# A change to a kernel

A Trainium2 kernel in Tile for eight cores. Each change is traced through the code before it is run; then its result is given, and at the end why.

## The inputs

From the reference program:

~~~python
D_MODEL = 2048
BATCH = 1
SEQ = 256
DEPTH = 4
N_MIXERS = 3
EPS = 1e-6
BLOCK = 128
NEG_INF = -1e30
N_BUCKETS = 32
MAX_DISTANCE = 128
N_BIAS_HEADS = 32
MEM_LEN = 256
MEM_HEADS = 4
MEM_HEAD_DIM = 256
MEM_WIDTH = MEM_HEADS * MEM_HEAD_DIM
SELF_WIDTH = D_MODEL
BRANCH_WIDTH = SELF_WIDTH + MEM_WIDTH
A_HEADS = 16
A_Q_LORA = 1536
A_KV_LORA = 512
A_NOPE = 128
A_ROPE = 64
A_V = 128
ROPE_THETA = 10000.0
A_IN = A_Q_LORA + A_KV_LORA + A_ROPE + MEM_WIDTH + BRANCH_WIDTH
B_HEADS = N_BIAS_HEADS
B_KV_HEADS = 4
B_HEAD_DIM = 64
IDX_HEADS = 16
IDX_DIM = 64
IDX_TOPK_MAX = 256
B_IN = (B_HEADS * B_HEAD_DIM + 2 * B_KV_HEADS * B_HEAD_DIM + IDX_HEADS * IDX_DIM
        + IDX_DIM + IDX_HEADS + MEM_WIDTH + BRANCH_WIDTH)
C_HEADS = N_BIAS_HEADS
C_KV_HEADS = 4
C_HEAD_DIM = 64
WINDOW = 128
C_IN = C_HEADS * C_HEAD_DIM + 2 * C_KV_HEADS * C_HEAD_DIM + MEM_WIDTH + BRANCH_WIDTH
N_A = (DEPTH + 2) // 3
N_B = (DEPTH + 1) // 3
N_C = DEPTH // 3
def setup_float32(seed: int = 0) -> dict:
    key = jax.random.key(0)
    ks = jax.random.split(key, 16)
    nrm = jax.random.normal
    f32 = jnp.float32
    return {
        "x": nrm(ks[0], (BATCH, SEQ, D_MODEL), f32),
        "mem": nrm(ks[1], (BATCH, MEM_LEN, D_MODEL), f32),
        "norm_in": 1.0 + 0.02 * nrm(ks[2], (DEPTH, D_MODEL), f32),
        "final_norm": 1.0 + 0.02 * nrm(ks[3], (D_MODEL,), f32),
        "mem_norm": 1.0 + 0.02 * nrm(ks[4], (D_MODEL,), f32),
        "rel_bias": 0.2 * nrm(ks[5], (N_BUCKETS, N_BIAS_HEADS), f32),
        "w_in_a": nrm(ks[6], (N_A, D_MODEL, A_IN), f32) * D_MODEL ** -0.5,
        "a_q_norm": 1.0 + 0.02 * nrm(ks[7], (N_A, A_Q_LORA), f32),
        "w_uq": nrm(ks[8], (N_A, A_Q_LORA, A_HEADS * (A_NOPE + A_ROPE)), f32) * A_Q_LORA ** -0.5,
        "a_kv_norm": 1.0 + 0.02 * nrm(ks[9], (N_A, A_KV_LORA), f32),
        "w_ukv": nrm(ks[10], (N_A, A_KV_LORA, A_HEADS * (A_NOPE + A_V)), f32) * A_KV_LORA ** -0.5,
        "w_in_b": nrm(ks[11], (N_B, D_MODEL, B_IN), f32) * D_MODEL ** -0.5,
        "w_in_c": nrm(ks[12], (N_C, D_MODEL, C_IN), f32) * D_MODEL ** -0.5,
        "c_sinks": nrm(ks[13], (N_C, C_HEADS), f32),
        "w_mem_kv": nrm(ks[14], (DEPTH, D_MODEL, 2 * MEM_WIDTH), f32) * D_MODEL ** -0.5,
        "w_out": nrm(ks[15], (DEPTH, BRANCH_WIDTH, D_MODEL), f32) * BRANCH_WIDTH ** -0.5,
    }
def setup_float32(seed=0):
    import zlib
    import numpy as np
    out = dict(_drawn_inputs(seed))
    spreads = {}
    factors = {'norm_in': 3.601,
     'final_norm': 2.943,
     'mem_norm': 8.0,
     'a_q_norm': 8.0,
     'a_kv_norm': 8.0,
     'c_sinks': 5.247}
    for name, (base, spread) in spreads.items():
        noise = np.random.default_rng([zlib.crc32(name.encode()), seed]).standard_normal(out[name].shape)
        drawn = base * np.exp(spread * noise) if base else spread * noise
        out[name] = __import__('jax').numpy.asarray(drawn.astype(out[name].dtype))
    for name, factor in factors.items():
        out[name] = (out[name] * factor).astype(out[name].dtype)
    return out
def setup_inputs():
    return {k: jnp.asarray(v).astype(jnp.bfloat16) for k, v in setup_float32(0).items()}
~~~

## The kernel

This version passes the check below. Parts that the changes do not touch are left out, as marked.

~~~python
import math
import numpy as np
import ml_dtypes
import concourse.bass as bass
from concourse import mybir
ACT = mybir.ActivationFunctionType
ALU = mybir.AluOpType
AX = mybir.AxisListType
F32 = mybir.dt.float32
F16 = mybir.dt.float16
# ... lines 11 to 16 stand in the diff
    return {}
def _bucket(rel):
    n = np.maximum(rel, 0)
# ... lines 20 to 67 left out
def kernel(tc, ins, outs):
    from contextlib import ExitStack
    with ExitStack() as es:
        _Kernel(tc, ins, outs, es).build()
class _Kernel:
    def __init__(self, tc, ins, outs, es):
        self.tc, self.nc, self.ins, self.outs = tc, tc.nc, ins, outs
        p = lambda name, bufs=1, **kw: es.enter_context(tc.tile_pool(name=name, bufs=bufs, **kw))
        self.cp = p("const")
        self.wp = p("wts")
        self.ap = p("act")
        self.sp = p("small")
# ... lines 80 to 88 stand in the diff
        return self.sp.tile(shape, dt, name=tag, tag=tag, bufs=bufs)
    def load_const(self, name, arr):
        nc = self.nc
        dt = {"float32": F32, "float16": F16, "bfloat16": BF}[arr.dtype.name]
        d = nc.inline_tensor(arr, name=f"cst_{name}")
# ... lines 94 to 104 stand in the diff
        n = len(ks) * len(xs)
        i = 0
        for k in ks:
            for x in xs:
                self.mm(out, w(k), x(k), i == 0, i == n - 1)
                i += 1
    def split(self, t, hi, lo):
        self.nc.scalar.copy(hi, t)
        self.nc.vector.tensor_tensor(lo, t, hi, ALU.subtract)
    def rstd_col(self, u, n):
        nc = self.nc
        l = self.s([128, 4], F32, "rs_l")
        r = self.s([128, 4], F32, "rs_r")
        z = self.s([128, 4], F32, "rs_z")
        o = self.s([128, 4], F32, "rs_o", bufs=6)
        nc.scalar.activation(l[:, :n], u, ACT.Ln)
        nc.scalar.activation(r[:, :n], l[:, :n], ACT.Exp, scale=-0.5)
        nc.vector.tensor_tensor(z[:, :n], r[:, :n], r[:, :n], ALU.mult)
        nc.vector.tensor_tensor(z[:, :n], z[:, :n], u, ALU.mult)
        nc.vector.tensor_scalar(z[:, :n], z[:, :n], -0.5, 1.5, ALU.mult, ALU.add)
        nc.vector.tensor_tensor(o[:, :n], r[:, :n], z[:, :n], ALU.mult)
        return o
    def bcast(self, col, tag, bufs=1):
        nc = self.nc
        d = self.s([128, 256], F32, "bc_d")
        for b in range(2):
            nc.vector.tensor_scalar(d[:, 128 * b:128 * b + 128], self.identf[:], col[:, b:b + 1], None, ALU.mult)
        ps = self.acc()
        self.mm(ps[:, :256], self.onesf[:], d[:], True, True)
        o = self.s([128, 256], F32, tag, bufs=bufs)
        nc.scalar.copy(o[:], ps[:, :256])
        return o
    def build(self):
        nc, tc, ins = self.nc, self.tc, self.ins
        self.pid = pid = nc.sync.partition_id()
        self.vpid = vpid = nc.vector.partition_id()
# ... lines 141 to 167 stand in the diff
        nc.vector.memset(self.onesf[:], 1.0)
        gps = self.trp(BF)
        nc.tensor.transpose(gps[:, :128], grow[:], self.identb[:])
        gt = self.cp.tile([128, 128], F32, name="gt")
        nc.vector.tensor_copy(gt[:], gps[:, :128])
        self.gown = gown = self.cp.tile([128, 6, 2], F32, name="gown")
        for n, base in enumerate((32, 48, 64, 80, 96, 112)):
            nc.vector.tensor_copy(gown[:, n, :], gt[:, bass.ds(vpid * 2 + base, 2)])
        self.xT, rx = self.load_T(xraw, gt, 0, "x")
        self.xr = self.s([128, 2, 256], F32, "xr", bufs=2)
        for j in range(2):
            ps = self.trp(BF)
            for b in range(2):
# ... lines 181 to 187 stand in the diff
        self.layer_b(1)
        self.layer_c(2)
        self.layer_a(3, 1, None)
        self.finish()
    def setup_mem(self):
        nc = self.nc
        self.memT, rm = self.load_T(self.mraw, self.gt, 16, "m")
        self.mcol = rm[1]
        self.MB = self.bcast(self.mcol, "MB")
    def setup_rest(self):
        nc, cst = self.nc, self.cst
        for n in ("swa", "swp", "onehot", "selu", "repu", "pick"):
            setattr(self, n, self.load_const(n, cst[n]))
        d = nc.inline_tensor(cst["cmask"], name="cst_cmask")
        self.cmask = self.cp.tile([32, 256], F32, name="c_cmask")
# ... lines 203 to 209 stand in the diff
            ps = self.acc()
            self.mm(ps[:, :384], rbb[:, h, :], self.onehot[:], True, True)
            nc.vector.tensor_copy(rrow[:, h, :], ps[:, :384])
        scr = self.dp.tile([128 * 1536], BF, name="scr_bias")
        nc.sync.dma_start(out=scr[:].rearrange("(p f) -> p f", p=128), in_=rrow[:].rearrange("p h f -> p (h f)"))
        self.TT = self.cp.tile([128, 4, 256], BF, name="TT")
# ... lines 216 to 218 left out
        self.BM = self.cp.tile([128, 4, 256], BF, name="BM")
        for h in range(4):
            nc.vector.tensor_tensor(self.BM[:, h, :], self.TT[:, h, :], self.swa[:], ALU.add)
        snk = self.cp.tile([128, 4], BF, name="snk")
        nc.sync.dma_start(out=snk[:], in_=self.ins["c_sinks"][0:1, bass.ds(self.pid * 4, 4)].to_broadcast([128, 4]))
        self.sink = self.cp.tile([128, 4], F32, name="sink")
        nc.vector.tensor_copy(self.sink[:], snk[:])
    def load_T(self, raw, gt, gbase, nm):
        nc = self.nc
        u = self.s([128, 2], F32, "u_" + nm)
# ... lines 229 to 268 stand in the diff
            self.setup_mem()
        wk, wv = self.load_memw(i)
# ... lines 271 to 277 stand in the diff
        with tc.collective(replica_groups=G, shared_outs=[mka[:]], sems=1, stream="mem") as cc:
            (r,) = cc.sems
            inc = cc.remote_dma_broadcast_einops(mka[:], mk[:], remote_sem=r, repeat="R p l t -> S p R l t")
            cc.wait_inc(r, inc, acquire=[mka[:]])
        mkp = self.s([128, 2, nl, 256], F16, "mkp", bufs=1)
# ... lines 283 to 293 stand in the diff
        for b in range(2):
            self.evac_col(ps[:, 128 * b:128 * b + 128], self.mcol[:, b:b + 1], [mv[:, l, b, :] for l in range(nv)])
        return mkp, mv
# ... lines 297 to 300 left out
    def evac(self, ps, B, dst, nl, scale=1.0):
        nc = self.nc
        if nl == 1:
            nc.vector.scalar_tensor_tensor(dst[:, 0, :], ps, scale, B, ALU.mult, ALU.mult)
        else:
            t = self.s([128, 256], F32, "tmp", bufs=8)
            nc.vector.scalar_tensor_tensor(t[:], ps, scale, B, ALU.mult, ALU.mult)
            self.split(t[:], dst[:, 0, :], dst[:, 1, :])
    def evac_col(self, ps, col, dsts):
        nc = self.nc
        nc.scalar.activation(dsts[0], ps, ACT.Copy, scale=col)
        if len(dsts) > 1:
            nc.vector.scalar_tensor_tensor(dsts[1], ps, col, dsts[0], ALU.mult, ALU.subtract)
    def gates(self, wg, xs):
        nc = self.nc
# ... lines 316 to 326 stand in the diff
            nc.vector.tensor_tensor(sg[:], t[:], e[:], ALU.mult)
            out[j] = sg
        return out
    def softmax_pt(self, S, nk, scale, nl, sink=None):
        nc = self.nc
        m = self.s([128, 1], F32, "sm_m", bufs=4)
        nm = self.s([128, 1], F32, "sm_nm", bufs=4)
# ... lines 334 to 395 left out
    def mem_attn(self, mqp, mkp, mv, sg, ysend, nlq, nlv):
        probs = []
        for b in range(2):
            S = self.att()
            ops = [(0, 0)] + ([(1, 0), (0, 1)] if nlq > 1 else [])
            n = 0
            for sl in range(2):
                for (lq, lk) in ops:
                    self.mm(S[:, :256], mqp[:, sl, lq, 128 * b:128 * b + 128], mkp[:, sl, lk, :], n == 0, n == 2 * len(ops) - 1)
# ... lines 405 to 414 stand in the diff
            for n, j in enumerate((2, 0, 1)):
                inc = cc.remote_dma_broadcast_einops(ya[:, :, j], ysend[j][:], remote_sem=cc.sems[n], repeat="R p l t -> S p R l t")
                cc.wait_inc(cc.sems[n], inc, acquire=[ya[:, :, j]])
        pss = [self.acc(), self.acc()]
# ... lines 419 to 455 stand in the diff
        for b in range(2):
            for m in range(2):
                self.mm(ps[:, b:b + 1], sq[m][:, 128 * b:128 * b + 128], self.onesf[:, 0:1], m == 0, m == 1)
        o = self.s([128, 2], F32, "ssc")
        nc.vector.tensor_copy(o[:], ps[:, 0:2])
        return o
    def layer_a(self, i, j, win):
        nc, tc, ins = self.nc, self.tc, self.ins
        two = i == 0
        nl = 2 if two else 1
        xs = self.xT[:nl]
        wcq, wmq, wkr, wg = win or self.load_win_a(j)
        cqs = self.s([128, 3, nl, 256], F16, "cqs", bufs=1)
# ... lines 469 to 481 stand in the diff
            inc = cc.remote_dma_broadcast_einops(cqa[:, :, 0:2], cqs[:, 0:2], remote_sem=cc.sems[0], repeat="R p m l t -> S p R m l t")
            inc1 = cc.remote_dma_broadcast_einops(ssa[:], ssc[:], remote_sem=cc.sems[1], repeat="R p b -> S p R b")
            inc2 = cc.remote_dma_broadcast_einops(cqa[:, :, 2], cqs[:, 2], remote_sem=cc.sems[2], repeat="R p l t -> S p R l t")
            cc.wait_inc(cc.sems[0], inc, acquire=[cqa[:, :, 0:2]])
# ... lines 486 to 497 stand in the diff
            nc.vector.scalar_tensor_tensor(up[:, n, :], up[:, n, :], 1.0 / d, ue[:], ALU.mult, ALU.add)
        rc = self.rstd_col(up[:].rearrange("p a b -> p (a b)"), 4)
# ... lines 500 to 539 stand in the diff
        for h in range(2):
            t = self.s([128, nl, 256], F16, f"krp{h}", bufs=1)
            nc.vector.memset(t[:], 0.0)
            nc.vector.tensor_copy(t[64 * h:64 * h + 64], kr[64 * h:64 * h + 64])
            krp.append(t)
        ysend = [self.s([128, nl, 256], F16, f"ys{q}", bufs=1) for q in range(3)]
        mqp = self.s([128, 2, nl, 256], F16, "mqp", bufs=1)
        nc.vector.tensor_copy(mqp[:], cqa[:, bass.ds(self.pairbase(), 2), 2])
        self.mem_attn(mqp, mkp, mv, sg, ysend, nl, nl)
        ops = [(0, 0)] + ([(1, 0), (0, 1)] if two else [])
        for h in range(2):
            probs = []
            for b in range(2):
                nk = 128 * (b + 1)
                S = self.att()
                n = 0
                for (a, kk) in ((qn[h], kn[h]), (qr, krp[h])):
                    for (lq, lk) in ops:
                        self.mm(S[:, :nk], a[:, lq, 128 * b:128 * b + 128], kk[:, lk, :nk], n == 0, False)
                        n += 1
# ... lines 560 to 571 stand in the diff
        hl = self.s([128, 2, 256], F16, "ro_hl")
        nc.vector.tensor_tensor(t[:], ps, B[:], ALU.mult)
        self.split(t[:], hl[:, 0, :], hl[:, 1, :])
        r = self.acc()
        for l in range(2):
            self.mm(r[:, :256], self.rot[:], hl[:, l, :], l == 0, l == 1)
        a = self.s([128, 256], F32, "tmp", bufs=8)
        nc.vector.tensor_tensor(t[:], t[:], self.cosT[:], ALU.mult)
        nc.vector.tensor_tensor(a[:], r[:, :256], self.sinT[:], ALU.mult)
        nc.vector.tensor_tensor(t[:], t[:], a[:], ALU.add)
        if nl == 1:
            nc.scalar.copy(dst[:, 0, :], t[:])
        else:
            self.split(t[:], dst[:, 0, :], dst[:, 1, :])
# ... lines 586 to 594 stand in the diff
            cc.wait_inc(cc.sems[0], inc, acquire=[mqa[:]])
        mqp = self.s([128, 2, nl, 256], F16, "mqp", bufs=1)
        nc.vector.tensor_copy(mqp[:], mqa[:, bass.ds(self.pairbase(), 2)])
        return mqp
    def q_proj(self, wq, xs, nl):
# ... lines 600 to 615 stand in the diff
                for b in range(2):
                    nk = 128 * (b + 1)
                    S = self.att()
                    for n, (lq, lk) in enumerate(ops):
                        self.mm(S[:, :nk], q[m][:, lq, 128 * b:128 * b + 128], kp[par][:, lk, :nk], n == 0, False)
                    bs = biases(h, b)
                    for n, t in enumerate(bs):
                        self.mm(S[:, :nk], self.identb[:], t, False, n == len(bs) - 1)
# ... lines 624 to 627 left out
    def pad_v(self):
        nc = self.nc
        vp = [self.s([128, 2, 128], F16, f"vp{p}", bufs=1) for p in range(2)]
        for p in range(2):
            nc.vector.memset(vp[p][:], 0.0)
        return vp
    def layer_b(self, i):
        nc, tc, ins = self.nc, self.tc, self.ins
        w = ins["w_in_b"][0]
        p = self.pid
        grp = p // 2
        r = lambda ap: ap.rearrange("(a p) f -> p a f", p=128)
        xs2 = self.xT
# ... lines 641 to 657 stand in the diff
        nc.scalar.copy(vw(0), psv)
        nc.vector.tensor_tensor(vw(1), psv, vw(0), ALU.subtract)
        iqr = self.ap.tile([128, 8, 2, 32], F16, name="iqr")
        with tc.collective(replica_groups=G, shared_outs=[iqr[:]], sems=1) as cc:
            inc = cc.remote_dma_broadcast_einops(iqr[:], iqs[:], remote_sem=cc.sems[0], rearrange="R p S l u -> S p R l u")
            cc.wait_inc(cc.sems[0], inc, acquire=[iqr[:]])
# ... lines 664 to 670 stand in the diff
        vp = self.pad_v()
        iw = self.s([128, 2, 16], F32, "iw", bufs=1)
# ... lines 673 to 688 stand in the diff
        ikp = [self.s([128, 2, 256], F16, "qn") for q in range(2)]
        kp = [self.s([128, 2, 256], F16, f"krp{q}", bufs=1) for q in range(2)]
        for t in ikp + kp:
            nc.gpsimd.memset(t[:], 0.0)
        psl = ps[:].rearrange("p (l t) -> p l t", l=2)
        nc.vector.tensor_copy(ikp[0][0:64], kk[0:64])
        nc.vector.tensor_copy(ikp[1][64:128], psl[64:128])
        nc.vector.tensor_copy(kp[0][0:64], psl[0:64])
        nc.vector.tensor_copy(kp[1][64:128], kk[64:128])
        ps = self.acc()
# ... lines 699 to 718 left out
        ps = self.acc()
        self.mm(ps[0:32, :256], self.selu[:], ac[:], True, True)
        sc = self.s([32, 256], F32, "tmp", bufs=8)
        wk = self.s([32, 256], F32, "tmp", bufs=8)
# ... lines 723 to 725 left out
        for n in range(8):
            m8 = self.s([32, 8], F32, "m8")
            nc.vector.max(m8[:], cur[:])
            if n < 7:
                nc.vector.match_replace(wk[:], m8[:], cur[:], -3.0e38)
                cur = wk
        nc.vector.tensor_scalar(wk[:], sc[:], m8[:, 7:8], NEG, ALU.is_lt, ALU.mult)
        ms = self.s([32, 256], BF, "msend", bufs=1)
        nc.vector.tensor_tensor(ms[:], wk[:], self.cmask[:], ALU.add)
        mask = self.ap.tile([128, 2, 256], BF, name="mask")
        with tc.collective(replica_groups=G, shared_outs=[mask[:]], sems=1) as cc:
            inc = cc.remote_dma_broadcast_einops(mask[:], ms[:], remote_sem=cc.sems[0], repeat="R (b t) k -> S (R t) b k", sizes={"b": 2})
            cc.wait_inc(cc.sems[0], inc, acquire=[mask[:]])
# ... lines 739 to 745 stand in the diff
        TT = self.TT
        self.gqa(q, kp, vp, lambda h, b: [TT[:, h, 128 - 128 * b:256], mask[:, b, 0:128 + 128 * b]], sg, ysend, 2, None)
        self.out_proj(i, ysend, 1, wo, 1, 3)
    def layer_c(self, i):
        nc, tc, ins = self.nc, self.tc, self.ins
        w = ins["w_in_c"][0]
        p = self.pid
        grp = p // 2
# ... lines 754 to 785 stand in the diff
        BM = self.BM
        self.gqa(q, kp, vp, lambda h, b: [BM[:, h, 128 - 128 * b:256]], sg, ysend, 1, lambda h: self.sink[:, h:h + 1])
# ... lines 788 to 793 stand in the diff
            o = self.ap.tile([128, 2048], BF, name=f"ofin{b}", tag=("mT", "mka")[b])
            for g in range(4):
                ps = self.trp(F16)
                for k in range(4):
                    nc.tensor.transpose(ps[:, 128 * k:128 * k + 128], x(4 * g + k)[:, 128 * b:128 * b + 128], self.identh[:])
                if g % 2:
                    nc.scalar.activation(o[:, 512 * g:512 * g + 512], ps[:], ACT.Copy, scale=self.rcol[:, b:b + 1])
# ... lines 801 to 803 left out
~~~

## The check

Each version is built for the chip and then run in the instruction-level simulator with its race detector on. The run must end, and the outputs must be finite and agree with the reference within bounds. A version can fail by a data race, a semaphore race, a deadlock, NaN or inf, wrong values, a read of memory that it has not written, or a refusal by the build. The simulator fills memory that was never written with NaN and refuses most reads of bytes that still belong to an earlier tile. Tile gives a tile its slot at its first write; tiles of one tag take their slots in the order in which the code first writes them, while other ready work may be reordered; a deadlock over slots is found when the kernel is built.

## Change 1, to the kernel above

~~~diff
--- before.py
+++ after.py
@@ -11,6 +11,7 @@
 BF = mybir.dt.bfloat16
 G = [list(range(8))]
 NEG = -1e30
+NUNITS = 19
 EPS = 1e-6
 C = 8
 def input_shard_spec():
@@ -80,9 +81,9 @@
         self.ps = es.enter_context(tc.psum_pool(name="psum", bufs=1))
         self.dp = es.enter_context(tc.tile_pool(name="dram", bufs=1, space=bass.MemoryType.DRAM))
     def acc(self):
-        return self.ps.tile([128, 512], F32, name="acc", tag="acc", bufs=4)
+        return self.ps.tile([128, 512], F32, name="acc", tag="acc", bufs=3)
     def att(self):
-        return self.ps.tile([128, 512], F32, name="att", tag="att", bufs=2)
+        return self.ps.tile([128, 512], F32, name="att", tag="att", bufs=3)
     def trp(self, dt=F16):
         return self.ps.tile([128, 512], dt, name="trp", tag="trp", bufs=2)
     def s(self, shape, dt, tag, bufs=2):
@@ -94,11 +95,18 @@
         t = self.cp.tile(list(arr.shape), dt, name=f"c_{name}")
         nc.sync.dma_start(out=t[:], in_=d[:, :])
         return t
-    def wload(self, src, rows, cols, tag, bufs=1):
+    def unit(self, shape, name):
+        return self.wp.tile(shape, BF, name=name, tag="unit", bufs=NUNITS)
+    def wload(self, src, rows, cols, name, per=None):
         n = rows // 128
-        t = self.wp.tile([128, n, cols], BF, name=tag, tag=tag, bufs=bufs)
-        self.nc.sync.dma_start(out=t[:], in_=src.rearrange("(a p) f -> p a f", p=128))
-        return t
+        per = per or max(1, min(n, 2048 // cols))
+        us = []
+        for k0 in range(0, n, per):
+            m = min(per, n - k0)
+            t = self.unit([128, m, cols], name)
+            self.nc.sync.dma_start(out=t[:], in_=src[128 * k0:128 * (k0 + m), :].rearrange("(a p) f -> p a f", p=128))
+            us.append(t)
+        return lambda k: us[k // per][:, k % per, :]
     def mm(self, out, l, r, start, stop):
         self.nc.tensor.matmul(out, lhsT=l, rhs=r, start=start, stop=stop, skip_group_check=True)
     def proj(self, out, w, xs, ks):
@@ -141,27 +149,27 @@
         x_in, mem_in = ins["x"], ins["mem"]
         cst = _consts()
         self.identb = self.load_const("identb", cst["identb"])
-        xraw = self.wp.tile([128, 2, 2048], BF, name="xraw", tag="w_out")
-        for b in range(2):
-            nc.sync.dma_start(out=xraw[:, b, :], in_=x_in[0, 128 * b:128 * b + 128, :])
         grow = self.cp.tile([128, 128], BF, name="grow")
         rr = lambda ap: ap.rearrange("(a p) -> a p", p=128)
-        nc.sync.dma_start(out=grow[0:16, :], in_=rr(ins["norm_in"][0, :]))
-        nc.sync.dma_start(out=grow[16:32, :], in_=rr(ins["mem_norm"][:]))
+        nc.scalar.dma_start(out=grow[0:16, :], in_=rr(ins["norm_in"][0, :]))
+        nc.scalar.dma_start(out=grow[16:32, :], in_=rr(ins["mem_norm"][:]))
         for j in range(2):
             o = 32 + 16 * j
-            nc.sync.dma_start(out=grow[o:o + 12, :], in_=rr(ins["a_q_norm"][j, :]))
-            nc.sync.dma_start(out=grow[o + 12:o + 16, :], in_=rr(ins["a_kv_norm"][j, :]))
+            nc.scalar.dma_start(out=grow[o:o + 12, :], in_=rr(ins["a_q_norm"][j, :]))
+            nc.scalar.dma_start(out=grow[o + 12:o + 16, :], in_=rr(ins["a_kv_norm"][j, :]))
         for i in range(1, 4):
-            nc.sync.dma_start(out=grow[48 + 16 * i:64 + 16 * i, :], in_=rr(ins["norm_in"][i, :]))
-        nc.sync.dma_start(out=grow[112:128, :], in_=rr(ins["final_norm"][:]))
+            nc.scalar.dma_start(out=grow[48 + 16 * i:64 + 16 * i, :], in_=rr(ins["norm_in"][i, :]))
+        nc.scalar.dma_start(out=grow[112:128, :], in_=rr(ins["final_norm"][:]))
+        xraw = [self.unit([128, 2048], "xraw") for b in range(2)]
+        for b in range(2):
+            nc.sync.dma_start(out=xraw[b][:], in_=x_in[0, 128 * b:128 * b + 128, :])
         self.identf = self.load_const("identf", cst["identf"])
         wcq0 = self.load_win_a(0)
         xown = self.ap.tile([128, 2, 256], BF, name="xown")
         nc.sync.dma_start(out=xown[:], in_=x_in[0, :, bass.ds(pid * 256, 256)].rearrange("(b p) f -> p b f", p=128))
-        mraw = self.wp.tile([128, 2, 2048], BF, name="mraw", tag="w_uq")
-        for b in range(2):
-            nc.sync.dma_start(out=mraw[:, b, :], in_=mem_in[0, 128 * b:128 * b + 128, :])
+        mraw = [self.unit([128, 2048], "mraw") for b in range(2)]
+        for b in range(2):
+            nc.sync.dma_start(out=mraw[b][:], in_=mem_in[0, 128 * b:128 * b + 128, :])
         for n in ("identh", "tri", "cosT", "sinT", "rot"):
             setattr(self, n, self.load_const(n, cst[n]))
         self.onesf = self.cp.tile([128, 128], F32, name="onesf")
@@ -181,7 +189,8 @@
                 nc.tensor.transpose(ps[:, 128 * b:128 * b + 128], xown[:, b, 128 * j:128 * j + 128], self.identb[:])
             nc.vector.tensor_copy(self.xr[:, j, :], ps[:, :256])
         self.u, self.rcol = rx
-        self.RB = self.bcast(self.rcol, "RB")
+        self._rb = self.bcast(self.rcol, "RB")
+        self.xorder = list(range(16))
         self.memT = None
         self.mraw, self.gt, self.cst = mraw, gt, cst
         self.layer_a(0, 0, wcq0)
@@ -203,7 +212,7 @@
         nc.sync.dma_start(out=self.cmask[:], in_=d[bass.ds(self.pid * 32, 32), :])
         rb = self.cp.tile([32, 4], BF, name="rb")
         nc.sync.dma_start(out=rb[:], in_=self.ins["rel_bias"][:, bass.ds(self.pid * 4, 4)])
-        rrow = self.wp.tile([128, 4, 384], BF, name="rrow", tag="w_qr")
+        rrow = self.unit([128, 4, 384], "rrow")
         rbb = self.cp.tile([32, 4, 128], BF, name="rbb")
         for h in range(4):
             nc.vector.tensor_copy(rbb[:, h, :], rb[:, h:h + 1].to_broadcast([32, 128]))
@@ -229,40 +238,48 @@
         hl = self.ap.tile([128, 16, 2, 256], F16, name=nm + "T", tag="xa" if nm == "x" else "mT")
         hi, lo = hl[:, :, 0, :], hl[:, :, 1, :]
         for b in range(2):
-            nc.scalar.activation(hl[:, 0:4].rearrange("p a l t -> p (a l t)"), raw[:, b, :], ACT.Square, accum_out=u[:, b:b + 1])
+            nc.scalar.activation(hl[:, 0:4].rearrange("p a l t -> p (a l t)"), raw[b][:], ACT.Square, accum_out=u[:, b:b + 1])
         nc.vector.tensor_scalar(u[:], u[:], 1.0 / 2048, EPS, ALU.mult, ALU.add)
         for kd in range(16):
             ps = self.trp(BF)
             for b in range(2):
-                nc.tensor.transpose(ps[:, 128 * b:128 * b + 128], raw[:, b, 128 * kd:128 * kd + 128], self.identb[:])
+                nc.tensor.transpose(ps[:, 128 * b:128 * b + 128], raw[b][:, 128 * kd:128 * kd + 128], self.identb[:])
             g = gt[:, gbase + kd:gbase + kd + 1]
             nc.scalar.activation(hi[:, kd, :], ps[:, :256], ACT.Copy, scale=g)
             nc.vector.scalar_tensor_tensor(lo[:, kd, :], ps[:, :256], g, hi[:, kd, :], ALU.mult, ALU.subtract)
         rcol = self.rstd_col(u[:], 2)
         return ((lambda k, hi=hi: hi[:, k, :]), (lambda k, lo=lo: lo[:, k, :])), (u, rcol)
+    def dup(self, t):
+        self.nc.gpsimd.tensor_copy(t[:, :, 64:128], t[:, :, 0:64])
     def load_win_a(self, j):
         w = self.ins["w_in_a"]
         p = self.pid
-        cq = self.wload(w[j, :, bass.ds(p * 256, 256)], 2048, 256, "w_a256")
+        cq = self.wload(w[j, :, bass.ds(p * 256, 256)], 2048, 256, "w_cq")
         mq = self.wload(w[j, :, bass.ds(p * 128 + 2112, 128)], 2048, 128, "w_mq")
-        kr = self.wp.tile([128, 16, 128], BF, name="w_128", tag="w_128")
-        for d in range(2):
-            self.nc.sync.dma_start(out=kr[:, :, 64 * d:64 * d + 64], in_=w[j, :, 2048:2112].rearrange("(a p) f -> p a f", p=128))
+        kr = self.unit([128, 16, 128], "w_kr")
+        self.nc.sync.dma_start(out=kr[:, :, 0:64], in_=w[j, :, 2048:2112].rearrange("(a p) f -> p a f", p=128))
+        self.dup(kr)
         g = self.load_gate(w[j], 3136)
         return cq, mq, kr, g
     def load_gate(self, w, off):
-        g = self.wp.tile([128, 16, 384], BF, name="w_gate", tag="w_gate")
-        r = lambda ap: ap.rearrange("(a p) f -> p a f", p=128)
-        self.nc.sync.dma_start(out=g[:, :, 0:256], in_=r(w[:, bass.ds(self.pid * 256 + off, 256)]))
-        self.nc.sync.dma_start(out=g[:, :, 256:384], in_=r(w[:, bass.ds(self.pid * 128 + off + 2048, 128)]))
-        return g
+        gm = self.wload(w[:, bass.ds(self.pid * 128 + off + 2048, 128)], 2048, 128, "w_gm")
+        gs = self.wload(w[:, bass.ds(self.pid * 256 + off, 256)], 2048, 256, "w_gs")
+        return [lambda k: gs(k)[:, 0:128], lambda k: gs(k)[:, 128:256], gm]
     def load_memw(self, i):
         w = self.ins["w_mem_kv"]
         mk = self.wload(w[i, :, bass.ds(self.pid * 128, 128)], 2048, 128, "w_mk")
         mv = self.wload(w[i, :, bass.ds(self.pid * 128 + 1024, 128)], 2048, 128, "w_mv")
         return mk, mv
     def load_wout(self, i):
-        return self.wload(self.ins["w_out"][i, :, bass.ds(self.pid * 256, 256)], 3072, 256, "w_out")
+        w = self.ins["w_out"][i, :, bass.ds(self.pid * 256, 256)]
+        us = {}
+        for j in (2, 0, 1):
+            t = self.unit([128, 8, 256], "w_out")
+            src = w[2048:3072, :].rearrange("(a p) f -> p a f", p=128) if j == 2 else \
+                w[0:2048, :].rearrange("(a j p) f -> j p a f", p=128, j=2)[j]
+            self.nc.sync.dma_start(out=t[:], in_=src)
+            us[j] = t
+        return us
     def memkv(self, i, two, hl):
         nc, tc = self.nc, self.tc
         if self.memT is None:
@@ -271,7 +288,7 @@
         xs = self.memT if two else self.memT[:1]
         nl = 2 if hl else 1
         ps = self.acc()
-        self.proj(ps[:, :256], lambda k: wk[:, k, :], xs, range(16))
+        self.proj(ps[:, :256], wk, xs, range(16))
         mk = self.s([128, nl, 256], F16, "mk", bufs=1)
         self.evac(ps[:, :256], self.MB[:], mk, nl)
         mka = self.ap.tile([128, 8, nl, 256], F16, name=f"mka{i}", tag="mka", bufs=1)
@@ -283,11 +300,10 @@
         nc.vector.tensor_copy(mkp[:], mka[:, bass.ds(self.pairbase(), 2), :, :])
         ps = self.acc()
         for b in range(2):
-            self.proj(ps[:, 128 * b:128 * b + 128], lambda k, b=b: None, [], [])
             n = 0
             for k in range(16):
                 for x in xs:
-                    self.mm(ps[:, 128 * b:128 * b + 128], x(k)[:, 128 * b:128 * b + 128], wv[:, k, :], n == 0, n == 16 * len(xs) - 1)
+                    self.mm(ps[:, 128 * b:128 * b + 128], x(k)[:, 128 * b:128 * b + 128], wv(k), n == 0, n == 16 * len(xs) - 1)
                     n += 1
         nv = 2 if two else 1
         mv = self.s([128, nv, 2, 128], F16, "mv")
@@ -316,11 +332,11 @@
         out = {}
         for j in (2, 0, 1):
             ps = self.acc()
-            self.proj(ps[:, :256], lambda k: wg[:, k, 128 * j:128 * j + 128], xs, range(16))
+            self.proj(ps[:, :256], wg[j], xs, self.xorder)
             t = self.s([128, 256], F32, "tmp", bufs=8)
             e = self.s([128, 256], F32, "tmp", bufs=8)
             sg = self.s([128, 256], F32, f"sg{j}", bufs=1)
-            nc.vector.tensor_tensor(t[:], ps[:, :256], self.RB[:], ALU.mult)
+            nc.vector.tensor_tensor(t[:], ps[:, :256], self.norm()[:], ALU.mult)
             nc.scalar.activation(e[:], t[:], ACT.Exp, scale=-1.0)
             nc.vector.tensor_scalar(e[:], e[:], 1.0, 3.0e38, ALU.add, ALU.min)
             nc.vector.reciprocal(e[:], e[:])
@@ -405,10 +421,10 @@
                     n += 1
             probs.append(self.softmax_pt(S[:, :256], 256, 1.0 / 16, nlv))
         pts = self.transpose_p(probs, False)
-        O = self.att()
+        O = self.acc()
         self.pv(O[:, :256], [lambda kb, l=l: mv[:, l, kb, :] for l in range(nlv)], pts, False, True, True)
         self.out_y(O[:, :256], sg[2], ysend, 2, nlv)
-    def out_proj(self, i, ysend, nl, wo, nlx, gidx, last=False):
+    def out_proj(self, i, ysend, nl, wo, nlx, gidx):
         nc, tc = self.nc, self.tc
         ya = self.ap.tile([128, 8, 3, nl, 256], F16, name=f"ya{i}", tag="cqa")
         with tc.collective(replica_groups=G, shared_outs=[ya[:]], sems=3) as cc:
@@ -419,37 +435,49 @@
         for n, j in enumerate((2, 0, 1)):
             for m in range(2):
                 for R in range(8):
-                    a = 16 + R if j == 2 else 2 * R + j
                     for l in range(nl):
-                        self.mm(pss[m][:, :256], wo[:, a, 128 * m:128 * m + 128], ya[:, R, j, l, :],
+                        self.mm(pss[m][:, :256], wo[j][:, R, 128 * m:128 * m + 128], ya[:, R, j, l, :],
                                 n == 0 and R == 0 and l == 0, n == 2 and R == 7 and l == nl - 1)
+        filler = self.memkv(i + 1, False, i == 0) if i < 3 else None
         xn = self.s([128, 2, 256], F32, "xr", bufs=2)
         xs = self.s([128, 2, nlx, 256], F16, "cqs", bufs=1)
         sq = [self.s([128, 256], F32, "tmp", bufs=8) for _ in range(2)]
-        for m in range(2):
-            g = self.gown[:, gidx, m:m + 1]
-            nc.vector.tensor_tensor(xn[:, m, :], pss[m][:, :256], self.xr[:, m, :], ALU.add)
-            nc.scalar.activation(xs[:, m, 0, :], xn[:, m, :], ACT.Copy, scale=g)
-            nc.scalar.activation(sq[m][:], xn[:, m, :], ACT.Square)
-            if nlx > 1:
-                nc.vector.scalar_tensor_tensor(xs[:, m, 1, :], xn[:, m, :], g, xs[:, m, 0, :], ALU.mult, ALU.subtract)
-        self.xr = xn
-        ssc = self.ss_cols(sq)
         xa = self.ap.tile([128, 8, 2, nlx, 256], F16, name=f"xa{i}", tag="xa")
         ssa = self.s([128, 8, 2], F32, "ssa")
-        with tc.collective(replica_groups=G, shared_outs=[xa[:], ssa[:]], sems=2) as cc:
-            inc = cc.remote_dma_broadcast_einops(xa[:], xs[:], remote_sem=cc.sems[0], repeat="R p m l t -> S p R (m l) t" if False else "R p m l t -> S p R m l t")
-            inc2 = cc.remote_dma_broadcast_einops(ssa[:], ssc[:], remote_sem=cc.sems[1], repeat="R p b -> S p R b")
-            cc.wait_inc(cc.sems[0], inc, acquire=[xa[:]])
-            cc.wait_inc(cc.sems[1], inc2, acquire=[ssa[:]])
-        u = self.s([128, 2], F32, "u_x")
-        nc.vector.reduce_sum(u[:], ssa[:].rearrange("p r b -> p b r"), axis=AX.X)
-        nc.vector.tensor_scalar(u[:], u[:], 1.0 / 2048, EPS, ALU.mult, ALU.add)
-        self.u = u
-        self.rcol = self.rstd_col(u[:], 2)
+        with tc.collective(replica_groups=G, shared_outs=[xa[:], ssa[:]], sems=3) as cc:
+            incs = []
+            for m in range(2):
+                g = self.gown[:, gidx, m:m + 1]
+                nc.vector.tensor_tensor(xn[:, m, :], pss[m][:, :256], self.xr[:, m, :], ALU.add)
+                nc.scalar.activation(xs[:, m, 0, :], xn[:, m, :], ACT.Copy, scale=g)
+                if nlx > 1:
+                    nc.vector.scalar_tensor_tensor(xs[:, m, 1, :], xn[:, m, :], g, xs[:, m, 0, :], ALU.mult, ALU.subtract)
+                incs.append(cc.remote_dma_broadcast_einops(xa[:, :, m], xs[:, m], remote_sem=cc.sems[m], repeat="R p l t -> S p R l t"))
+                nc.scalar.activation(sq[m][:], xn[:, m, :], ACT.Square)
+            ssc = self.ss_cols(sq)
+            inc2 = cc.remote_dma_broadcast_einops(ssa[:], ssc[:], remote_sem=cc.sems[2], repeat="R p b -> S p R b")
+            for m in range(2):
+                cc.wait_inc(cc.sems[m], incs[m], acquire=[xa[:, :, m]])
+            cc.wait_inc(cc.sems[2], inc2, acquire=[ssa[:]])
+        self.xr = xn
+        self.next_mem = filler
+        self.ssa = ssa
         self.xT = tuple((lambda k, l=l: xa[:, k // 2, k % 2, l, :]) for l in range(nlx))
-        if not last:
-            self.RB = self.bcast(self.rcol, "RB")
+        self.xorder = list(range(0, 16, 2)) + list(range(1, 16, 2))
+        self._rb = None
+    def rstd(self):
+        self.norm()
+        return self.rcol
+    def norm(self):
+        if self._rb is None:
+            nc = self.nc
+            u = self.s([128, 2], F32, "u_x")
+            nc.vector.reduce_sum(u[:], self.ssa[:].rearrange("p r b -> p b r"), axis=AX.X)
+            nc.vector.tensor_scalar(u[:], u[:], 1.0 / 2048, EPS, ALU.mult, ALU.add)
+            self.u = u
+            self.rcol = self.rstd_col(u[:], 2)
+            self._rb = self.bcast(self.rcol, "RB")
+        return self._rb
     def ss_cols(self, sq):
         nc = self.nc
         ps = self.att()
@@ -469,13 +497,13 @@
         sq = [self.s([128, 256], F32, "tmp", bufs=8) for _ in range(2)]
         for m in range(2):
             ps = self.acc()
-            self.proj(ps[:, :256], lambda k: wcq[:, k, 128 * m:128 * m + 128], xs, range(16))
+            self.proj(ps[:, :256], lambda k: wcq(k)[:, 128 * m:128 * m + 128], xs, self.xorder)
             self.evac_col(ps[:, :256], self.gown[:, j, m:m + 1], [cqs[:, m, l, :] for l in range(nl)])
             nc.scalar.activation(sq[m][:], ps[:, :256], ACT.Square)
         ssc = self.ss_cols(sq)
         ps = self.acc()
-        self.proj(ps[:, :256], lambda k: wmq[:, k, :], xs, range(16))
-        self.evac(ps[:, :256], self.RB[:], cqs[:, 2], nl)
+        self.proj(ps[:, :256], wmq, xs, self.xorder)
+        self.evac(ps[:, :256], self.norm()[:], cqs[:, 2], nl)
         cqa = self.ap.tile([128, 8, 3, nl, 256], F16, name=f"cqa{i}", tag="cqa")
         ssa = self.s([128, 8, 2], F32, "ssa")
         with tc.collective(replica_groups=G, shared_outs=[cqa[:], ssa[:]], sems=3) as cc:
@@ -486,12 +514,13 @@
             cc.wait_inc(cc.sems[1], inc1, acquire=[ssa[:]])
             cc.wait_inc(cc.sems[2], inc2, acquire=[cqa[:, :, 2]])
         ps = self.acc()
-        self.proj(ps[:, :256], lambda k: wkr[:, k, :], xs, range(16))
+        self.proj(ps[:, :256], lambda k: wkr[:, k, :], xs, self.xorder)
         kr = self.s([128, nl, 256], F16, "kr", bufs=1)
-        self.rope(ps[:, :256], self.RB, kr, nl)
+        self.rope(ps[:, :256], self.norm(), kr, nl)
         up = self.s([128, 2, 2], F32, "u_c")
         nc.vector.reduce_sum(up[:, 0, :], ssa[:, 0:6, :].rearrange("p r b -> p b r"), axis=AX.X)
         nc.vector.reduce_sum(up[:, 1, :], ssa[:, 6:8, :].rearrange("p r b -> p b r"), axis=AX.X)
+        self.norm()
         ue = self.s([128, 2], F32, "u_e")
         nc.vector.tensor_scalar(ue[:], self.u[:], EPS, None, ALU.mult)
         for n, d in ((0, 1536), (1, 512)):
@@ -500,40 +529,38 @@
         QB = self.bcast(rc[:, 0:2], "QB")
         KB = self.bcast(rc[:, 2:4], "KB")
         sg = self.gates(wg, xs)
-        mkp, mv = self.memkv(i, two, two)
-        wuq = self.wload(ins["w_uq"][j, :, bass.ds(self.pid * 384, 384)], 1536, 384, "w_uq")
-        wukv = self.wload(ins["w_ukv"][j, :, bass.ds(self.pid * 512, 512)], 512, 512, "w_ukv")
+        mkp, mv = self.memkv(0, True, True) if i == 0 else self.next_mem
+        wukv = self.wload(ins["w_ukv"][j, :, bass.ds(self.pid * 512, 512)], 512, 512, "w_ukv", per=4)
+        wuq = self.wload(ins["w_uq"][j, :, bass.ds(self.pid * 384, 384)], 1536, 384, "w_uq", per=4)
         wo = self.load_wout(i)
         cx = [lambda k, l=l: cqa[:, k // 2, k % 2, l, :] for l in range(nl)]
         kx = [lambda k, l=l: cqa[:, 6 + k // 2, k % 2, l, :] for l in range(nl)]
         kn, qn = [], []
         for h in range(2):
             ps = self.acc()
-            self.proj(ps[:, :256], lambda k: wukv[:, k, 256 * h:256 * h + 128], kx, range(4))
+            self.proj(ps[:, :256], lambda k: wukv(k)[:, 256 * h:256 * h + 128], kx, range(4))
             t = self.s([128, nl, 256], F16, "kn")
             self.evac(ps[:, :256], KB[:], t, nl)
             kn.append(t)
         v = self.s([128, nl, 2, 256], F16, "v", bufs=1)
-        wv = wukv[:].rearrange("p k (h two d) -> p k h two d", h=2, two=2)
+        wv = lambda k: wukv(k).rearrange("p (h two d) -> p h two d", h=2, two=2)[:, :, 1, :]
         for b in range(2):
             ps = self.acc()
             n = 0
             for k in range(4):
                 for x in kx:
-                    self.mm(ps[:, :256], x(k)[:, 128 * b:128 * b + 128], wv[:, k, :, 1, :], n == 0, n == 4 * nl - 1)
+                    self.mm(ps[:, :256], x(k)[:, 128 * b:128 * b + 128], wv(k), n == 0, n == 4 * nl - 1)
                     n += 1
             self.evac_col(ps[:, :256], rc[:, 2 + b:3 + b], [v[:, l, b, :] for l in range(nl)])
         for h in range(2):
             ps = self.acc()
-            self.proj(ps[:, :256], lambda k: wuq[:, k, 192 * h:192 * h + 128], cx, range(12))
+            self.proj(ps[:, :256], lambda k: wuq(k)[:, 192 * h:192 * h + 128], cx, range(12))
             t = self.s([128, nl, 256], F16, "qn")
             self.evac(ps[:, :256], QB[:], t, nl)
             qn.append(t)
         ps = self.acc()
-        wr = self.wp.tile([128, 12, 128], BF, name="w_qr", tag="w_qr")
-        for h in range(2):
-            nc.gpsimd.tensor_copy(wr[:, :, 64 * h:64 * h + 64], wuq[:, :, 192 * h + 128:192 * h + 192])
-        self.proj(ps[:, :256], lambda k: wr[:, k, :], cx, range(12))
+        wr = lambda k: wuq(k).rearrange("p (h d) -> p h d", h=2)[:, :, 128:192]
+        self.proj(ps[:, :256], wr, cx, range(12))
         qr = self.s([128, nl, 256], F16, "qr", bufs=1)
         self.rope(ps[:, :256], QB, qr, nl)
         krp = []
@@ -560,12 +587,12 @@
                 self.mm(S[:, nk - 128:nk], self.identb[:], self.tri[:], False, True)
                 probs.append(self.softmax_pt(S[:, :nk], nk, 192.0 ** -0.5, nl))
             pts = self.transpose_p(probs, True)
-            O = self.att()
+            O = self.acc()
             self.pv(O[:, :256], [lambda kb, l=l: v[:, l, kb, 128 * h:128 * h + 128] for l in range(nl)], pts, True, True, True)
             self.out_y(O[:, :256], sg[h], ysend, h, nl)
         if i == 0:
             self.setup_rest()
-        self.out_proj(i, ysend, nl, wo, 2 if i == 0 else 1, 2 if i == 0 else 5, last=i == 3)
+        self.out_proj(i, ysend, nl, wo, 2 if i == 0 else 1, 2 if i == 0 else 5)
     def rope(self, ps, B, dst, nl):
         nc = self.nc
         t = self.s([128, 256], F32, "tmp", bufs=8)
@@ -586,9 +613,9 @@
     def mq_gather(self, wmq, xs, nl, i):
         tc, nc = self.tc, self.nc
         ps = self.acc()
-        self.proj(ps[:, :256], lambda k: wmq[:, k, :], xs, range(16))
+        self.proj(ps[:, :256], wmq, xs, self.xorder)
         mq = self.s([128, nl, 256], F16, "mq", bufs=1)
-        self.evac(ps[:, :256], self.RB[:], mq, nl)
+        self.evac(ps[:, :256], self.norm()[:], mq, nl)
         mqa = self.ap.tile([128, 8, nl, 256], F16, name=f"mqa{i}", tag="cqa")
         with tc.collective(replica_groups=G, shared_outs=[mqa[:]], sems=1, stream="mem") as cc:
             inc = cc.remote_dma_broadcast_einops(mqa[:], mq[:], remote_sem=cc.sems[0], repeat="R p l t -> S p R l t")
@@ -600,16 +627,16 @@
         out = []
         for m in range(2):
             ps = self.acc()
-            self.proj(ps[:, :256], lambda k: wq[:, k, 128 * m:128 * m + 128], xs, range(16))
+            self.proj(ps[:, :256], lambda k: wq(k)[:, 128 * m:128 * m + 128], xs, self.xorder)
             t = self.s([128, nl, 256], F16, "q")
-            self.evac(ps[:, :256], self.RB[:], t, nl, scale=0.125)
+            self.evac(ps[:, :256], self.norm()[:], t, nl, scale=0.125)
             out.append(t)
         return out
     def gqa(self, q, kp, vp, biases, sg, ysend, nl, sink):
         nc = self.nc
         ops = [(0, 0)] + ([(1, 0), (0, 1)] if nl > 1 else [])
         for m in range(2):
-            O = self.att()
+            O = self.acc()
             for par in range(2):
                 h = 2 * m + par
                 probs = []
@@ -641,17 +668,17 @@
         xs = self.xT[:1]
         o_k, o_v, o_iq, o_ik, o_iw, o_mq, o_g = 2048, 2304, 2560, 3584, 3648, 3664, 4688
         wiq = self.wload(w[:, bass.ds(p * 128 + o_iq, 128)], 2048, 128, "w_mk")
-        wkk = self.wp.tile([128, 16, 128], BF, name="w_128", tag="w_128")
+        wkk = self.unit([128, 16, 128], "w_kk")
         nc.sync.dma_start(out=wkk[:, :, 0:64], in_=r(w[:, o_ik:o_ik + 64]))
         nc.sync.dma_start(out=wkk[:, :, 64:128], in_=r(w[:, bass.ds(grp * 64 + o_k, 64)]))
-        wvw = self.wp.tile([128, 16, 80], BF, name="w_v", tag="w_v")
+        wvw = self.unit([128, 16, 80], "w_v")
         nc.sync.dma_start(out=wvw[:, :, 0:64], in_=r(w[:, bass.ds(grp * 64 + o_v, 64)]))
         nc.sync.dma_start(out=wvw[:, :, 64:80], in_=r(w[:, o_iw:o_iw + 16]))
-        wq = self.wload(w[:, bass.ds(p * 256, 256)], 2048, 256, "w_a256")
+        wq = self.wload(w[:, bass.ds(p * 256, 256)], 2048, 256, "w_q")
         wmq = self.wload(w[:, bass.ds(p * 128 + o_mq, 128)], 2048, 128, "w_mq")
         wg = self.load_gate(w, o_g)
         ps = self.acc()
-        self.proj(ps[:, :256], lambda k: wiq[:, k, :], xs2, range(16))
+        self.proj(ps[:, :256], wiq, xs2, self.xorder)
         iqs = self.s([128, 8, 2, 32], F16, "mq", bufs=1)
         vw = lambda l: iqs[:, :, l, :].rearrange("p s (b t) -> p b s t", b=2)
         psv = ps[:, :256].rearrange("p (b s t) -> p b s t", b=2, s=8)
@@ -664,7 +691,7 @@
         ps = self.acc()
         for b in range(2):
             n = 0
-            for k in range(16):
+            for k in self.xorder:
                 for x in xs2:
                     self.mm(ps[:, 128 * b:128 * b + 80], x(k)[:, 128 * b:128 * b + 128], wvw[:, k, :], n == 0, n == 31)
                     n += 1
@@ -673,16 +700,16 @@
         for b in range(2):
             nc.vector.tensor_copy(iw[:, b, :], ps[:, 128 * b + 64:128 * b + 80])
             for q in range(2):
-                self.evac_col(ps[:, 128 * b:128 * b + 64], self.rcol[:, b:b + 1], [vp[q][:, b, 64 * q:64 * q + 64]])
+                self.evac_col(ps[:, 128 * b:128 * b + 64], self.rstd()[:, b:b + 1], [vp[q][:, b, 64 * q:64 * q + 64]])
         iwd = self.dp.tile([256, 16], F32, name="iwd")
         nc.sync.dma_start(out=iwd[:].rearrange("(b p) f -> p b f", p=128), in_=iw[:])
         iwu = self.s([32, 16], F32, "iwu", bufs=1)
         for b in range(2):
             nc.sync.dma_start(out=iwu[16 * b:16 * b + 16, :], in_=iwd[bass.ds(p * 16 + 128 * b, 16), :])
         ps = self.acc()
-        self.proj(ps[:, :256], lambda k: wkk[:, k, :], xs2, range(16))
+        self.proj(ps[:, :256], lambda k: wkk[:, k, :], xs2, self.xorder)
         kk = self.s([128, 2, 256], F16, "kn")
-        self.evac(ps[:, :256], self.RB[:], kk, 2)
+        self.evac(ps[:, :256], self.norm()[:], kk, 2)
         ps = self.acc()
         for l in range(2):
             self.mm(ps[:, 256 * l:256 * l + 256], self.swp[:], kk[:, l, :], True, True)
@@ -739,7 +766,7 @@
         mqp = self.mq_gather(wmq, xs, 2, i)
         q = self.q_proj(wq, xs, 2)
         sg = self.gates(wg, xs)
-        mkp, mv = self.memkv(i, False, True)
+        mkp, mv = self.next_mem
         wo = self.load_wout(i)
         ysend = [self.s([128, 1, 256], F16, f"ys{n}", bufs=1) for n in range(3)]
         self.mem_attn(mqp, mkp, mv, sg, ysend, 2, 1)
@@ -754,32 +781,32 @@
         r = lambda ap: ap.rearrange("(a p) f -> p a f", p=128)
         xs = self.xT[:1]
         wmq = self.wload(w[:, bass.ds(p * 128 + 2560, 128)], 2048, 128, "w_mq")
-        wkk = self.wp.tile([128, 16, 128], BF, name="w_128", tag="w_128")
-        for d in range(2):
-            nc.sync.dma_start(out=wkk[:, :, 64 * d:64 * d + 64], in_=r(w[:, bass.ds(grp * 64 + 2048, 64)]))
-        wvw = self.wp.tile([128, 16, 80], BF, name="w_v", tag="w_v")
+        wkk = self.unit([128, 16, 128], "w_kk")
+        nc.sync.dma_start(out=wkk[:, :, 0:64], in_=r(w[:, bass.ds(grp * 64 + 2048, 64)]))
+        self.dup(wkk)
+        wvw = self.unit([128, 16, 80], "w_v")
         nc.sync.dma_start(out=wvw[:, :, 0:64], in_=r(w[:, bass.ds(grp * 64 + 2304, 64)]))
-        wq = self.wload(w[:, bass.ds(p * 256, 256)], 2048, 256, "w_a256")
+        wq = self.wload(w[:, bass.ds(p * 256, 256)], 2048, 256, "w_q")
         wg = self.load_gate(w, 3584)
         mqp = self.mq_gather(wmq, xs, 1, i)
         ps = self.acc()
-        self.proj(ps[:, :256], lambda k: wkk[:, k, :], xs, range(16))
+        self.proj(ps[:, :256], lambda k: wkk[:, k, :], xs, self.xorder)
         kp = [self.s([128, 1, 256], F16, f"krp{q}", bufs=1) for q in range(2)]
         for q in range(2):
             nc.gpsimd.memset(kp[q][:], 0.0)
             sl = slice(64 * q, 64 * q + 64)
-            nc.vector.tensor_tensor(kp[q][sl, 0, :], ps[sl, :256], self.RB[sl, :], ALU.mult)
-        ps = self.acc()
-        for b in range(2):
-            for k in range(16):
-                self.mm(ps[:, 128 * b:128 * b + 64], xs[0](k)[:, 128 * b:128 * b + 128], wvw[:, k, 0:64], k == 0, k == 15)
+            nc.vector.tensor_tensor(kp[q][sl, 0, :], ps[sl, :256], self.norm()[sl, :], ALU.mult)
+        ps = self.acc()
+        for b in range(2):
+            for n, k in enumerate(self.xorder):
+                self.mm(ps[:, 128 * b:128 * b + 64], xs[0](k)[:, 128 * b:128 * b + 128], wvw[:, k, 0:64], n == 0, n == 15)
         vp = self.pad_v()
         for b in range(2):
             for q in range(2):
-                self.evac_col(ps[:, 128 * b:128 * b + 64], self.rcol[:, b:b + 1], [vp[q][:, b, 64 * q:64 * q + 64]])
+                self.evac_col(ps[:, 128 * b:128 * b + 64], self.rstd()[:, b:b + 1], [vp[q][:, b, 64 * q:64 * q + 64]])
         q = self.q_proj(wq, xs, 1)
         sg = self.gates(wg, xs)
-        mkp, mv = self.memkv(i, False, False)
+        mkp, mv = self.next_mem
         wo = self.load_wout(i)
         ysend = [self.s([128, 1, 256], F16, f"ys{n}", bufs=1) for n in range(3)]
         self.mem_attn(mqp, mkp, mv, sg, ysend, 1, 1)
@@ -788,6 +815,7 @@
         self.out_proj(i, ysend, 1, wo, 1, 4)
     def finish(self):
         nc = self.nc
+        self.norm()
         x = self.xT[0]
         out = self.outs[0]
         for b in range(2):
~~~

### Trace

1. Hunks in diff order.
   - `NUNITS = 19`; PSUM tag `acc` goes 4 to 3 and `att` 2 to 3, with `trp` at 2.
   - `unit()`/`wload()`: every weight tile goes to one tag `unit`, 19 slots.
   - `build`: `grow` loads move to the scalar queue; `xraw` and `mraw` become unit pairs; `_rb`, `xorder` are new. `rrow` becomes a unit.
   - `load_T` indexes `raw[b]`; `dup` is new; `load_win_a`, `load_gate`, `load_wout` are split.
   - `memkv` takes callables; `gates` uses `wg[j]`, `xorder`, `norm()`.
   - `O` moves to `acc`. `out_proj` gains a `memkv(i + 1, ...)` filler and sends `xa` in two halves, 3 semaphores.
   - `norm()`/`rstd()` become lazy. `layer_a` reads `wr` as a strided view. Layers b and c use units and `next_mem`; `finish` calls `norm()`.

2. Shapes against the unit slot. 2048 bf16 values are 4096 B. `w_cq` has per = 2048/256 = 8, so 2 units. The 128-column weights have per 16, so 1 unit. `w_ukv` is 4 x 512 = 2048, 1 unit; `w_uq` is 4 x 384 = 1536, 3 units; `w_out` is 3 units of 8 x 256. All fit one slot.

3. Do 19 slots deadlock? Number the first writes.
   - `xraw` 1-2, `cq` 3-4, `mq` 5, `kr` 6, `gm` 7, `gs` 8-9, `mraw` 10-11, memory weights 12-13, `wukv` 14, `wuq` 15-17, `wo` 18-20, `rrow` 21.
   - Tile 20 needs one earlier tile released, such as `xraw[0]`, whose readers are in `load_T`. Tile 21 can follow `xraw[1]`.
   - The filler is 22-23, over 3-4, read by the first projection.
   - Layer b takes 24-32 at its head, over 5-13: all read in layer 0 or its setup. Its `wo` is 33-35 over 14-16, its filler 36-37 over 17-18.
   - Layer c takes 38-45 over 19-26, all read in layer 0 or b. `wo` is 46-48 over 27-29, the filler 49-50 over 30-31.
   - Layer 3 takes 51-57 over 32-38 and 58-64 over 39-45.
   No reader of tile n-19 depends on tile n, so no cycle over units.

4. PSUM banks: 3 + 3 + 2 = 8, each tile one bank, matching the 8 banks that the Trainium skill's PSUM page gives. Can `acc` lock in `out_proj`? `pss` holds two; the filler's key projection takes the third, and its value projection needs a fourth.
   The key bank frees after `evac`. Should rotation instead ask for `pss[0]`, its reader `nc.vector.tensor_tensor(xn[:, m, :], pss[m][:, :256], ...)` needs only matmuls already issued and `self.xr`. The `mkp` copy on Vector may wait for the memory collective, whose send needs `mk`. No cycle.

5. Lazy `norm()` takes an `acc` through `bcast` while the caller holds one `ps`: two of three. In `gqa`, `O` is one `acc` while `S` uses `att`. Lines 699 to 718 are left out; whether they hold more than three `acc` at once is not shown.

6. Does `norm()` see the right sums? `self.ssa` is set only in `out_proj`. `ssa` has 2 buffers: a0 #1, out0 #2, out1 #3, out2 #4, a3 #5, out3 #6. `norm()` in layer 3 runs at the `mq` evacuation and reads #4 before #5 is sent. #6 replaces #4 after that read. `self.norm()` also precedes `self.u` in `ue`, so `u` is current.
   `rs_o` has 6 buffers: x 1, rc 2, mem 3, norms 4, 5, 6, rc 7 over 1, final 8 over 2. `mcol` (3) is never replaced.

7. The split send. `xa[:, :, m]` has shape [128, 8, nlx, 256] and `xs[:, m]` [128, nlx, 256], the pattern `R p l t -> S p R l t` already used for `ya`. Three semaphores serve three sends, each waited once with its own `inc`. Writing `xs[:, 1]` during the send of `xs[:, 0]` touches other bytes. The `Square` comes after the send and writes only `sq`. `ssc` is sent after `ss_cols`. Each wait acquires the half that its semaphore counts.

8. The filler's precision. `memkv(i + 1, False, i == 0)` gives layer 1 (False, True), layer 2 (False, False) and layer 3 (False, False), the three argument pairs removed. `mkp` has one buffer: `mkp` of layer i is last read in `mem_attn`, ahead of the filler in code order. `mv` has two. `memT` still owns tag `mT`; `ofin0` takes it only at the end.

9. Index checks. `"(a j p) f -> j p a f"` with j = 2 picks block 2a + j, equal to the old `a = 2 * R + j`; the last unit starts at row 2048, old block 16 + R. The gate order is `gs` low, `gs` high, `gm`, the old 0:128, 128:256, 256:384. `xorder` lists 0, 2, ..., 14, 1, ..., 15: every k once, and `proj` takes start from its own counter. In layer b `n` still reaches 31; in layer c `n == 15` closes.

10. Writers before reads. `dup` copies columns 0:64 to 64:128 on GpSimd, SBUF to SBUF, after the load that Tile orders. In layer c `wvw` columns 64:80 are unwritten but only `0:64` is read. `grow` is covered from partition 0 to 127, and the scalar loads need no `pid`.

11. Is `wr` a legal stationary operand? `wuq(k).rearrange("p (h d) -> p h d", h=2)[:, :, 128:192]` is [128, 2, 64]: partition from dim 0, two runs with step 192. It yields 128 columns in order 64h + d, as the old copy did. The passing code feeds such a three-dimensional view as the moving operand. The Trainium skill's SBUF page describes an operand as a start address and step/count pairs, and this view has that form. Whether the builder restricts the weight side is not shown.

12. Space. Old weight tags: 12288 + 9216 + 8192 + 3 x 4096 (`w_mq`, `w_128`, `w_mk`) + 12288 + 4096 + 4096 + 3072 + 2560 = 68096 B. New: 19 x 4096 = 77824 B, growth 9728 B. The `act` pool is 16384 + 16384 + 24576 + 8192 + 3072 = 68608 B. The printed `small` and `const` tiles come to roughly 64 KiB, so the printed sum lies near the 208 KiB that the skill's SBUF page calls approximately usable. Softmax and indexer tiles are left out, so the total cannot be formed. This stays an open risk of a refusal.

13. Weighing: no printed line shows a race, a cycle or a wrong index. The riskiest new access is the filler's `mkp`/`acc` use between the `pss` matmuls and their evacuation; it is closed by the `pss` readers depending on nothing in the filler. What remains is space, with the strided weight view second. The forecast is a pass, with a build refusal as the main alternative.

Verdict before the run: it passes the check (chance of passing: 66 in 100).

### Result

The version was refused by the build.

~~~text
AssertionError: matmul: the stationary operand (lhsT) lowers to [[1536, 128], [192, 2], [1, 64]], which must be a [K, M] pattern with exactly one free dimension (got 3 dims including the partition dim); slice or rearrange lhsT so its free dims merge (the compiler back end: "RHS AP can only have one free dimension")
~~~

## Trying a fix

Step 11 raised this operand and left the weight side open; the builder does restrict it. The message's 1536 is the row of a `wuq` unit, 4 x 384, over 128 partitions; [192, 2] and [1, 64] are the two runs of `wr`. As 192 is not 64, they cannot merge. `proj` passes `w(k)` as `lhsT`, so the change from a GpSimd copy to the strided `wr` view set it off. The similar `wv` view is the moving operand and stays legal; no other printed stationary operand has two free dimensions. The repair can supply 128 contiguous columns. A `unit` tile filled from the three `wuq` units supplies them without adding SBUF or splitting the PSUM output.

~~~diff
--- before.py
+++ after.py
@@ -560,6 +560,8 @@
             qn.append(t)
         ps = self.acc()
-        wr = lambda k: wuq(k).rearrange("p (h d) -> p h d", h=2)[:, :, 128:192]
-        self.proj(ps[:, :256], wr, cx, range(12))
+        wr = self.unit([128, 12, 128], "w_qr")
+        for k in range(12):
+            nc.gpsimd.tensor_copy(wr[:, k, :].rearrange("p (h d) -> p h d", h=2), wuq(k).rearrange("p (h d) -> p h d", h=2)[:, :, 128:192])
+        self.proj(ps[:, :256], lambda k: wr[:, k, :], cx, range(12))
         qr = self.s([128, nl, 256], F16, "qr", bufs=1)
         self.rope(ps[:, :256], QB, qr, nl)
~~~

Each `wr[:, k, :]` is one run of 128 columns in the order 64h + d. The tile needs 3072 B of a 4096 B slot. It becomes unit 21 over `xraw[1]`, and `rrow` 22 over the first `w_cq` unit; in layer 3 it is 66 over 47, layer c's first `w_out` unit. All those readers come earlier, so no slot cycle appears. The unproved SBUF total, and faults hidden behind the refusal, remain the main risks. Chance of passing: 64 in 100.

The patched version was refused by the build.

~~~text
ValueError: Not enough space for pool "small" with 59.28125 kb per partition, max_allocated=0 in MemoryType.SB. There was 51.75 kb per partition left
Pool allocated at kernel.py:76
~~~

### A second try, on top of the first

The run shows the first fault gone: the stationary-operand message no longer appears, and the space risk that steps 12 and 13 left open now does. Pool `small` asks for 59.28125 kb per partition and 51.75 kb are left, so 7.53125 kb are missing. The copied `wr` uses an existing slot and adds nothing. The cause is `NUNITS = 19`: 19 slots of 4 kb take 76 kb, against 66.5 kb for the old weight tags. Freeing one slot gives 55.75 kb, too little; freeing two gives 59.75 kb, enough. The repair must supply that space without losing live data. Lowering `NUNITS` to 17 keeps the shared units and leaves every `small` and `act` buffer as it is.

~~~diff
--- before.py
+++ after.py
@@ -12,5 +12,5 @@
 G = [list(range(8))]
 NEG = -1e30
-NUNITS = 19
+NUNITS = 17
 EPS = 1e-6
 C = 8
~~~

Pool `small` then fits with 0.46875 kb over. With 17 slots, `wo` of layer 0 is 18-20 over 1-3, `wr` 21 over 4, `rrow` 22 over 5 and the filler 23-24 over 6-7. Layer b starts at 25 over 8, layer c at 39 over 22 and layer 3 at 52 over 35; `wr` there is 66 over 49. Each displaced tile's readers precede and need nothing later. Left-out `acc` uses, with three banks, remain the main risk. Chance of passing: 68 in 100.

The patched version passed the check.

The run confirms that one packed run of 128 columns is accepted as `lhsT`, and that 17 slots fit and meet no deadlock; the patched version was not run on a chip. The patch cures both faults for the check. It gives up two weight slots and the copy-free `wr`. Two matmuls into `ps[64 * h:64 * h + 64, :256]`, one per head, might save the copies, but no run tested them.

## Why change 1 failed

Two rules decide the case. The message of the first run gives one: in a plain matmul, without a `perf_mode` such as DoubleRow, a stationary operand has exactly one free dimension, so columns in runs that do not merge cannot go in as they are: they can be packed first, go to separate matmuls or, like `wv`, be the moving operand. In the kernel before the change the `w_qr` tile, filled by GpSimd copies, protected this projection.

The second run gives the other: the pools share each partition's SBUF, and a pool must fit in what the pools allocated before it leave. `NUNITS` multiplies a slot that every weight tile shares, so each extra slot costs its full size on every partition. Before the change, tags of their own sizes kept the weights small enough.

On a chip. The build refuses this version, so no program exists and nothing reaches a chip.

The trace in hindsight. Step 11 found the right line and asked the right question, and admitted that a limit on the weight side was not shown, but leaned on an analogy: "The passing code feeds such a three-dimensional view as the moving operand." The moving side says nothing about the stationary side. It also leaned on the start-and-step form, which does not say how many free dims a stationary operand may have. The printed code held a clue: the removed lines spent two GpSimd copies packing exactly these columns, while `wv`, strided in the same way, went straight into `mm` as the right operand.

Step 12 named the second fault in advance: it computed the growth of 9728 B, placed the total near the limit and kept a refusal open. The packed `wr` took a slot that already existed, so the shortage was there in the version with change 1 alone, behind the operand refusal. Step 13 weighed both risks and still forecast a pass, although two open questions about the build remained. It also called the filler's `mkp`/`acc` use the riskiest new access; the access that the build refused was `wr`, and the patched version passes with the filler unchanged.

Step 3's numbering of the units agrees with the printed order of first writes. The patched version shifts it by one from `rrow` on and passes with two slots fewer.

To carry over. When a change removes a packing copy and feeds a slice straight to a matmul, write out the `lhsT` pattern as step and count pairs and check that its free dims merge into one; a strided view accepted as `rhs` does not show it is accepted as `lhsT`. When it also moves tiles to one shared tag, multiply slot size by slot count, and treat a total near the limit as a fault that may wait behind the first.
